# A change to a kernel

A Trainium2 kernel in raw Bass. Each change is traced through the code before it is run; then its result is given, and at the end why.

## The inputs

From the reference program:

~~~python
D_MODEL = 1024
BATCH = 1
SEQ = 512
DEPTH = 1
RET_HEADS = 4
RET_QK_DIM = 128
RET_V_DIM = 256
MLSTM_HEADS = 4
MLSTM_QK_DIM = 128
MLSTM_V_DIM = 256
CONV_WIDTH = 4
CHUNK = 128
ROPE_BASE = 10000.0
N_GROUPS = 4
EXPERTS_PER_GROUP = 8
N_EXPERTS = N_GROUPS * EXPERTS_PER_GROUP
TOP_K = 2
D_EXPERT = 512
MOE_BLOCK = 128
NORM_EPS = 1e-6
RET_QK = RET_HEADS * RET_QK_DIM
RET_V = RET_HEADS * RET_V_DIM
M_QK = MLSTM_HEADS * MLSTM_QK_DIM
M_V = MLSTM_HEADS * MLSTM_V_DIM
IN_SPLITS = (RET_QK, RET_QK, RET_V, RET_V, M_QK, M_QK, M_V, M_V, MLSTM_HEADS, MLSTM_HEADS, D_MODEL, D_MODEL)
D_IN = RET_QK * 2 + RET_V * 2 + M_QK * 2 + M_V * 2 + MLSTM_HEADS * 2 + D_MODEL * 2
kernel_name = "hybrid_retention_mlstm_hmoe"
_drawn_inputs = setup_inputs
def setup_inputs(seed: int = 0) -> dict:
    key = jax.random.key(seed)
    ks = jax.random.split(key, 24)
    L, D = DEPTH, D_MODEL
    def nrm(k, shape, scale):
        return jax.random.normal(k, shape, jnp.float32) * scale
    return {
        "x": nrm(ks[0], (BATCH, SEQ, D), 1.0),
        "norm_mix_w": 1.0 + nrm(ks[1], (L, D), 0.02),
        "w_in": nrm(ks[2], (L, D, D_IN), D ** -0.5),
        "ret_gn_w": 1.0 + nrm(ks[3], (L, RET_V), 0.02),
        "w_ret_branch": nrm(ks[4], (L, RET_V, D), RET_V ** -0.5),
        "mlstm_conv_w": nrm(ks[5], (L, CONV_WIDTH, 1, 2 * M_QK), CONV_WIDTH ** -0.5),
        "mlstm_conv_b": nrm(ks[6], (L, 2 * M_QK), 0.01),
        "b_igate": nrm(ks[7], (L, MLSTM_HEADS), 0.1),
        "b_fgate": jnp.linspace(3.0, 6.0, MLSTM_HEADS, dtype=jnp.float32)[None, :] + nrm(ks[8], (L, MLSTM_HEADS), 0.1),
        "mlstm_gn_w": 1.0 + nrm(ks[9], (L, M_V), 0.02),
        "w_mlstm_branch": nrm(ks[10], (L, M_V, D), M_V ** -0.5),
        "w_out": nrm(ks[11], (L, D, D), D ** -0.5),
        "norm_ffn_w": 1.0 + nrm(ks[12], (L, D), 0.02),
        "w_group": nrm(ks[13], (L, D, N_GROUPS), D ** -0.5),
        "b_group": nrm(ks[14], (L, N_GROUPS), 0.01),
        "w_expert_router": nrm(ks[15], (L, D, N_EXPERTS), D ** -0.5),
        "b_expert_router": nrm(ks[16], (L, N_EXPERTS), 0.01),
        "w_gate": nrm(ks[17], (L, N_EXPERTS, D, D_EXPERT), D ** -0.5),
        "w_up": nrm(ks[18], (L, N_EXPERTS, D, D_EXPERT), D ** -0.5),
        "w_down": nrm(ks[19], (L, N_EXPERTS, D_EXPERT, D), D_EXPERT ** -0.5),
        "norm_final_w": 1.0 + nrm(ks[20], (D,), 0.02),
    }
def setup_inputs(seed=0):
    import zlib
    import numpy as np
    out = dict(_drawn_inputs(seed))
    spreads = {}
    factors = {'ret_gn_w': 16.858,
     'mlstm_conv_b': 4.263,
     'b_igate': 64.0,
     'mlstm_gn_w': 10.724,
     'b_group': 16.979,
     'b_expert_router': 14.912,
     'norm_final_w': 8.726,
     'norm_ffn_w': 5.019}
    for name, (base, spread) in spreads.items():
        noise = np.random.default_rng([zlib.crc32(name.encode()), seed]).standard_normal(out[name].shape)
        drawn = base * np.exp(spread * noise) if base else spread * noise
        out[name] = jnp.asarray(drawn.astype(out[name].dtype))
    for name, factor in factors.items():
        out[name] = (out[name] * factor).astype(out[name].dtype)
    return out
~~~

## The kernel

This version passes the check below. Parts that the changes do not touch are left out, as marked.

~~~python
import concourse.bass as bass
from concourse import mybir
from contextlib import ExitStack
F32 = mybir.dt.float32
F32R = mybir.dt.float32r
F16 = mybir.dt.float16
I32 = mybir.dt.int32
ALU = mybir.AluOpType
ACT = mybir.ActivationFunctionType
AX = mybir.AxisListType
P = 128
T = 512
D = 1024
TT = T // P
KD = D // P
H = 4
DK = 128
DV = 256
# ... lines 19 to 31 left out
B_RQ, B_RK, B_RV, B_MQ, B_MK, B_MV, B_RG, B_GR, B_GM, B_MO, B_WR, B_WM, B_WO = 0, 1, 2, 4, 5, 6, 8, 10, 12, 14, 16, 18, 20
# ... lines 33 to 67 left out
def hybrid_block(nc, x, norm_mix_w, w_in, ret_gn_w, w_ret, conv_w, conv_b, b_i, b_f, mlstm_gn_w, w_mlstm, w_out,
                 norm_ffn_w, w_group, b_group, w_router, b_router, w_gate, w_up, w_down, norm_final_w, consts, out):
    ctx = ExitStack()
    with ctx:
# ... lines 72 to 74 left out
        def sem(name):
            return ctx.enter_context(nc.semaphore(name))
# ... lines 77 to 83 left out
        rkn = at("rkn", 56, [P, TT, 512])
# ... lines 85 to 96 left out
        selh = at("selh", 92.25, [H, H * P])
        rsg = at("rsg", 80, [P, 4, 512])
        mrg = at("mrg", 80, [P, KD, T])
        raw_moe = [at(f"raw_moe{s}", k, [P, 4, 512]) for s, k in
                   enumerate([64, 72, 0, 8, 16, 24, 80, 88, 32, 40, 48, 56, 96, 104, 112, 120, 144.5, 152.5])]
# ... lines 102 to 107 left out
        h2T = at("h2T", 144.5, [P, KD, T])
        irow = at("irow", 160.5, [P, T])
# ... lines 110 to 114 left out
        grow = at("grow", 174.5, [H, 5, T])
        gbc = at("gbc", 184.5, [P, H, T])
        mqT = at("mqT", 168.5, [P, H, T])
        mkT = at("mkT", 176.5, [P, H, T])
        sgm = at("sgm", 168.5, [P, KD, T])
# ... lines 120 to 124 left out
        hot = at("hot", 182.5, [P, T], F32R)
# ... lines 126 to 135 left out
        def small(name, shape, dt=F32):
            n = 1
            for s in shape[1:]:
                n *= s
            t = at(name, Small.top, shape, dt)
            Small.top += -(-n * 4 // 32) * 32 / KB
            return t
        vrow = at("vrow", 188.5, [64, P])
        wgr = at("wgr", 189, [P, KD, 2 * H])
        vcol = small("vcol", [P, 64])
        bif = small("bif", [H, 2])
        stat = small("stat", [P, 4, 16])
        rret = small("rret", [P, 16])
# ... lines 149 to 154 stand in the diff
        over = Small.top - 2 * P * 4 / KB
        wk = small("wk", [P, 2, P])
        what = at("what", over, [P, 2, TT, NE], F16)
        lg = at("lg", over + 1, [P, TT, 36])
        iot = at("iot", 188.5, [P, CAP])
        at16 = at("at16", 188.75, [P, 2, TT, CAP], F16)
        slotw = small("slotw", [P, 2, TT])
        cnt = small("cnt", [1, 2], I32)
        tok_tab = small("tok_tab", [P, PAIRS], I32)
        slot_tab = small("slot_tab", [P, PAIRS, 3])
        now = small("now", [P, 3])
        nwc = small("nwc", [P, KD])
        pos = small("pos", [P, 2, TT])
        tok_now = small("tok_now", [P, 1], I32)
        onesq = small("onesq", [P, P])
        ones16 = at("ones16", Small.top, [P, P], F16)
        before16 = at("before16", Small.top + 0.25, [P, P], F16)
        hot16 = at("hot16", Small.top + 0.5, [P, TT * NE], F16)
        rsq = small("rsq", [P, DV])
        assert base + Small.top * KB <= nc.sbuf_usable_end, (base + Small.top * KB, nc.sbuf_usable_end)
# ... lines 175 to 180 stand in the diff
        raw_in = [sem(f"raw_in{s}") for s in range(MIX_RAW)]
        moe_in = [sem(f"moe_in{s}") for s in range(MOE_RAW)]
        wh_ok, wl_ok = sem("heads_ready"), sem("tails_ready")
        pair_used = sem("pairs_used")
        full = [sem(f"bank_full{i}") for i in range(4)]
        free = [sem(f"bank_free{i}") for i in range(4)]
        v_own, a_own, p_own = sem("vector_own"), sem("scalar_own"), sem("pool_own")
        sq_ok, var_ok, root_ok = sem("squares"), sem("variance"), sem("root")
        vT, vC, zero_ok = sem("vectors_turned"), sem("vector_columns"), sem("memsets")
        xs_ok = [sem("x_scaled_even"), sem("x_scaled_odd")]
        at_ok = sem("slots_ready")
        it_ok, wrt_ok = sem("slot_numbers_ready"), sem("router_weights_ready")
        hT_ps, hTh_ok, hTl_ok = sem("h_turned"), sem("h_heads"), sem("h_tails")
        gwh_ok, gwl_ok, g_ps, grow_a = sem("gate_w_heads"), sem("gate_w_tails"), sem("gates_in_psum"), sem("gate_rows_copied")
# ... lines 195 to 202 stand in the diff
        conv_a, conv_v, conv_s, mqk_ok, wq_ok = (sem(n) for n in (
            "conv_first_tap", "conv_taps", "conv_sigmoid", "mqk_ready", "weighted_q_ready"))
        m_s, m_st, m_wk, m_o, m_rc, m_C, m_h = (sem(n) for n in (
            "ml_scores", "ml_weighted", "ml_keys", "ml_products", "ml_denominator", "ml_state", "ml_out"))
        rg_s, ret_ok, mo_v, hm_ok = sem("rgate_sigmoid"), sem("ret_gated"), sem("ml_gated"), sem("ml_normed")
        tr_ps, tr_h, tr_l = sem("out_turned"), sem("out_heads"), sem("out_tails")
        mg_ok, mgh_ok, mgl_ok = sem("merged"), sem("merged_heads"), sem("merged_tails")
        h2T_ps, h2T_v, h2T_a = (sem(n) for n in ("stream_turned", "turned_by_vector", "turned_by_scalar"))
        lg_ps, e1_in, e1_ok, e2_in, e2_ok, hot_in, pos_ps, hot_ok, tab_ps, tab_ok, cnt_ok = (sem(n) for n in (
            "logits", "group_exponents", "group_exps", "expert_exponents", "expert_exps", "routed", "positions",
            "one_hot_ready", "table_in_psum", "table_ready", "counts_ready"))
        gat, ww_ok, wt_ps, wt_ok, tok_c, now_ok = (sem(n) for n in (
            "gathered", "weights_by_expert", "weights_in_psum", "weight_table_ready", "token_column", "pair_columns"))
        xT_ps, xT_ok, first_used = sem("pair_x_turned"), sem("pair_x_copied"), sem("first_chunks_used")
        g_f, u_f, y_f = sem("gate_full"), sem("up_full"), [sem("y_full_left"), sem("y_full_right")]
        sg_ok, q_ok, h_ok, ht_ps, hf_ok = (sem(n) for n in ("gate_sigmoid", "silu_ready", "inner_ready", "inner_turned", "inner_copied"))
        yh_ok, yl_ok, oh_ok, c_ps, c_add = (sem(n) for n in ("y_heads", "y_tails", "token_hot", "combined", "combined_added"))
        fc_ps, fadd, fin_ok, out_in = (sem(n) for n in ("last_combined", "last_added", "out_ready", "out_stored"))
        pe_past, pool_past, sp_past = sem("tensor_past_waits"), sem("pool_past_waits"), sem("sync_past_waits")
# ... lines 222 to 241 left out
        def _(sp):
            for t in range(TT):
                sp.dma_start(xt[:, t, :], x[0][t * P:(t + 1) * P, :]).then_inc(x_in[t], 16)
            sp.dma_start(kc[:, :], consts[:, 0:K_SELH]).then_inc(c_in, 16)
            sp.dma_start(selh[:, :], consts[0:H, K_SELH:K_END]).then_inc(c_in, 16)
# ... lines 247 to 268 left out
            for n in range(MIX_RAW, 2 * BLOCKS):
                if n == 2 * B_WM + 2:
# ... lines 271 to 277 left out
                    sp.dma_start(brt[:, 0:NG], b_group[0:1, :].to_broadcast([P, NG])).then_inc(br_in, 16)
                    sp.dma_start(brt[:, NG:36], b_router[0:1, :].to_broadcast([P, NE])).then_inc(br_in, 16)
# ... lines 280 to 329 left out
            sp.dma_start(wfin, norm_final_w.rearrange("(a d) -> a d", a=1).to_broadcast([P, D])).then_inc(wf_in, 16)
# ... lines 331 to 335 left out
            most = sp.value_load(cnt[0:1, 0:1], min_val=0, max_val=T)
# ... lines 337 to 347 left out
        def _(pe):
            def turn(o, i, k=P):
                return nc.tensor.transpose(o, i, kc[0:k, K_IDENT:K_IDENT + k])
            pe.wait_ge(c_in, 32)
            pe.wait_ge(v_in, 80)
            turn(cb[:, 3, 0:64], vrow[:, :], 64).then_inc(vT, 1)
            for t in range(TT):
# ... lines 355 to 357 left out
                for k in range(KD):
                    m = turn((pj, cb)[k // 4][:, k % 4, t * P:(t + 1) * P], xs0[:, t, k * P:(k + 1) * P])
                    if t == TT - 1:
                        m.then_inc(hT_ps, 1)
            def mix_half(b, j, half, ah, al):
                s = j % RING
# ... lines 364 to 370 stand in the diff
                    cols = slice(i * P, (i + 1) * P)
                    for kk in range(2):
                        k = 2 * j + kk
# ... lines 374 to 377 left out
                        for n, (lhsT, rhs) in enumerate(ops):
# ... lines 379 to 381 left out
                    elif i == 3:
                        m.then_inc(pair_used, 1)
            def ret_scores(c, h):
                i, cs = 4 * c + h, slice(c * P, (c + 1) * P)
# ... lines 386 to 392 stand in the diff
            def ret_products(c, h):
                i, cs, hv = 4 * c + h, slice(c * P, (c + 1) * P), slice(h * DV, (h + 1) * DV)
                pe.wait_ge(r_st, i + 1)
                m = nc.tensor.matmul(cb[:, i % 2, P:P + DV], st[:, i % 2, :], rvo[:, c, hv], start=True, stop=c == 0)
                if c > 0:
                    pe.wait_ge(r_R, i - 3)
                    m = nc.tensor.matmul(cb[:, i % 2, P:P + DV], rqT[:, h, cs], Rst[:, h, :], start=False, stop=True)
                if c < TT - 1:
                    if i >= 2:
                        pe.wait_ge(r_R, i - 1)
                    m = nc.tensor.matmul(cb[:, 2 + i % 2, 0:DV], rkn[:, c, h * P:(h + 1) * P], rvo[:, c, hv], start=True, stop=True)
                m.then_inc(r_o, 1)
            def ml_scores(c, h):
                i, cs = 4 * c + h, slice(c * P, (c + 1) * P)
# ... lines 407 to 410 left out
                elif i >= 2:
                    pe.wait_ge(m_h, i - 1)
                    pe.wait_ge(m_C, min(i - 1, 12))
                nc.tensor.matmul(cb[:, i % 2, 0:P], mkT[:, h, cs], mqT[:, h, cs], start=True, stop=True)
                turn(cb[:, 2 + i % 2, 0:P], mkT[:, h, cs]).then_inc(m_s, 1)
            def ml_products(c, h):
                i, cs = 4 * c + h, slice(c * P, (c + 1) * P)
                pe.wait_ge(m_st, i + 1)
                m = nc.tensor.matmul(cb[:, i % 2, P:P + DA], st[:, i % 2, :], mva[:, c, h, :], start=True, stop=c == 0)
                if c > 0:
                    pe.wait_ge(m_C, i - 3)
                    pe.wait_ge(wq_ok, H)
                    m = nc.tensor.matmul(cb[:, i % 2, P:P + DA], gbc[:, h, cs], Cst[:, h, :], start=False, stop=True)
# ... lines 424 to 427 left out
            def turn_out(n, src):
# ... lines 429 to 431 left out
                elif n >= 4:
                    pe.wait_ge(tr_l, n - 3)
                if n in (8, 12):
                    pe.wait_ge(hm_ok, (n - 4) // 4)
# ... lines 436 to 441 stand in the diff
                    pe.wait_ge(gwl_ok, 2)
                    for k in range(KD):
# ... lines 444 to 460 stand in the diff
                    pe.wait_ge(tr_l, 2 * KD)
                for j in range(4):
                    if b == B_WO:
# ... lines 464 to 467 left out
                    if B_RG <= b < B_GM:
                        ml_scores(b - B_RG, j)
                    if b in (B_GM, B_GM + 1):
# ... lines 471 to 476 stand in the diff
                        if j == 3:
                            pe.wait_ge(grow_a, 2)
# ... lines 479 to 495 stand in the diff
                        ml_products(b - B_RG, j)
            def turn_stream(t):
                pe.wait_ge(free[t], BLOCKS)
                for half in range(2):
                    bank = cb[:, 2 * t + half, :] if t < 2 else pj[:, 2 * t + half - TT, :]
                    for k in range(4):
                        m = turn(bank[:, k * P:(k + 1) * P], x2[:, t, 512 * half + k:512 * (half + 1):4])
# ... lines 503 to 524 left out
            def turn_x(N, part):
# ... lines 526 to 528 left out
                for k in range(4):
                    m = turn(cb[:, part, k * P:(k + 1) * P], xg[:, 512 * part + k:512 * (part + 1):4])
# ... lines 531 to 583 left out
            def last_pair(r):
                n = PAIRS - 1
                N = r * PAIRS + n
# ... lines 587 to 596 left out
            def moe_round(r):
# ... lines 598 to 628 left out
                def pair(i, n):
                    N = N0 + i * LOOP_PAIRS + n
# ... lines 631 to 650 left out
            most = pe.value_load(cnt[0:1, 0:1], min_val=0, max_val=T)
# ... lines 652 to 656 left out
            N = extra * PAIRS + (PAIRS - 1)
# ... lines 658 to 667 left out
        def _(act):
            chain = [0]
            def own(ins):
                chain[0] += 1
                ins.then_inc(a_own, 1)
                act.wait_ge(a_own, chain[0])
            def mix_head(q):
                n = q // 2
                act.wait_ge(raw_in[n % MIX_RAW], 16 * (n // MIX_RAW + 1))
                if q >= RING:
                    wait_mix_pair(act, q - RING)
                nc.scalar.activation(wh[:, q % RING, :, :], raw_mix[n % MIX_RAW][:, 2 * (q % 2):2 * (q % 2) + 2, :], ACT.Copy).then_inc(wh_ok, 1)
# ... lines 680 to 685 stand in the diff
            root(0, TT)
            act.wait_ge(v_own, RSTD_STEPS)
            for t in (1, 3):
                nc.scalar.activation(xs0[:, t, :], xt[:, t, :], ACT.Copy, scale=stat[:, 2, t:t + 1]).then_inc(xs_ok[1], 1)
# ... lines 690 to 698 left out
            act.wait_ge(zero_ok, 3)
            for a in range(2):
                nc.scalar.activation(wgh[:, :, 32 * a:32 * a + H], wgr[:, :, H * a:H * a + H], ACT.Copy).then_inc(gwh_ok, 1)
            def bank_copy(b, i, dst):
                act.wait_ge(full[i], b + 1)
                nc.scalar.activation(dst, pj[:, i, :], ACT.Copy).then_inc(free[i], 1)
            def ret_output(i):
# ... lines 706 to 710 left out
                nc.scalar.activation(rvo[:, c, h * DV:(h + 1) * DV], cb[:, i % 2, P:P + DV], ACT.Copy).then_inc(r_out, 1)
            def ml_output(i):
                c, h = divmod(i, 4)
                act.wait_ge(m_rc, i + 1)
                nc.scalar.activation(mva[:, c, h, 0:DV], cb[:, i % 2, P:P + DV], ACT.Copy, scale=rden[:, i % 2:i % 2 + 1]).then_inc(m_h, 1)
# ... lines 716 to 720 left out
            for b in range(BLOCKS + 1):
                p = b - 1
                for i in range(4):
                    if p == B_RQ:
                        bank_copy(p, i, rqn[:, i, :])
                    if p == B_RK:
                        bank_copy(p, i, rkn[:, i, :])
                    if p in (B_RV, B_RV + 1):
                        bank_copy(p, i, rvo[:, i, 512 * (p - B_RV):512 * (p - B_RV + 1)])
                    if p in (B_MQ, B_MK):
                        if p == B_MQ and i == 0:
                            act.wait_ge(zero_ok, 3)
# ... lines 733 to 735 left out
                    if p in (B_MV, B_MV + 1):
                        h0 = 2 * (p - B_MV)
                        act.wait_ge(full[i], p + 1)
                        nc.scalar.activation(mva[:, i, h0:h0 + 2, 0:DV], pj[:, i, :].rearrange("p (h v) -> p h v", h=2), ACT.Copy).then_inc(free[i], 1)
# ... lines 740 to 759 left out
                    if p in (B_WM, B_WM + 1):
# ... lines 761 to 764 left out
                        nc.scalar.activation(mrgTh[:, ct, :], mrg[:, ct, :], ACT.Copy).then_inc(mgh_ok, 1)
                if b == BLOCKS:
                    break
                if b == B_RV:
                    act.wait_ge(g_ps, 1)
                    nc.scalar.activation(grow[:, 0, :], cb[0:H, 3, :], ACT.Identity, bias=bif[:, 0:1]).then_inc(grow_a, 1)
                    nc.scalar.activation(grow[:, 1, :], cb[32:32 + H, 3, :], ACT.Copy).then_inc(grow_a, 1)
                    act.wait_ge(f_abs, 1)
                    own(nc.scalar.activation(grow[:, 2, :], grow[:, 2, :], ACT.Exp, scale=-1.0))
                    nc.scalar.activation(grow[:, 2, :], grow[:, 2, :], ACT.Ln, bias=1.0).then_inc(f_log, 1)
                if b == B_MQ:
                    act.wait_ge(gex_in, 1)
                    nc.scalar.activation(gex[:, :, :], gex[:, :, :], ACT.Exp).then_inc(gex_ok, 1)
# ... lines 778 to 780 left out
                for j in range(4):
# ... lines 782 to 787 left out
                        ml_output(i - 1)
                    if q + LEAD < MIX_PAIRS:
                        mix_head(q + LEAD)
# ... lines 791 to 799 stand in the diff
                        for c in range(TT):
                            m = nc.scalar.activation(gbc[:, j, c * P:(c + 1) * P], gbc[:, j, c * P:(c + 1) * P], ACT.Exp, scale=-1.0,
                                                     bias=gcol[:, 3, 4 * j + c:4 * j + c + 1])
                        m.then_inc(wint_ok, 1)
                    if b in (B_MQ + 1, B_MK + 1):
# ... lines 805 to 807 left out
                        nc.scalar.activation(dst[:, j, :], convx[:, j, 3:3 + T], ACT.Identity, scale=vcol[:, 56 + n:57 + n], bias=vcol[:, 24 + n:25 + n]).then_inc(conv_a, 1)
# ... lines 809 to 812 left out
                    if B_RG <= b < B_GM:
# ... lines 814 to 817 left out
                        nc.scalar.activation(wk[:, i % 2, :], cb[:, 2 + i % 2, 0:P], ACT.Copy, scale=gex[:, 1, i:i + 1]).then_inc(m_wk, 1)
# ... lines 819 to 838 left out
            def stream_copy(t):
                act.wait_ge(h2T_ps, 2 * t + 2)
                bank = cb[:, 2 * t + 1, :] if t < 2 else pj[:, 2 * t + 1 - TT, :]
                nc.scalar.activation(h2T[:, 4:8, t * P:(t + 1) * P], bank.rearrange("p (k n) -> p k n", k=4), ACT.Copy).then_inc(h2T_a, 1)
# ... lines 843 to 857 left out
            def pair(N, last=False, first=False):
# ... lines 859 to 864 left out
                nc.scalar.activation(hf[:, :, :].rearrange("p f n -> p (f n)"), cb[:, 1, :], ACT.Copy).then_inc(hf_ok, 1)
                if not first:
                    act.wait_ge(c_ps, N * 8)
                for c in range(2):
                    act.wait_ge(y_f[c], N * 2 + 2)
                    nc.scalar.activation(yh[:, c * 512:(c + 1) * 512], pj[:, 2 + c, :], ACT.Copy, scale=now[:, 1:2]).then_inc(yh_ok, 1)
# ... lines 871 to 894 left out
        def _(dve):
            chain = [0]
            def own(ins):
                chain[0] += 1
                ins.then_inc(v_own, 1)
                dve.wait_ge(v_own, chain[0])
            V = nc.vector
            def mix_tail(q):
                dve.wait_ge(wh_ok, q + 1)
                n = q // 2
                V.tensor_tensor(wl[:, q % RING, :, :], raw_mix[n % MIX_RAW][:, 2 * (q % 2):2 * (q % 2) + 2, :],
                                wh[:, q % RING, :, :].bitcast(F32), ALU.subtract).then_inc(wl_ok, 1)
            def rstd(n, squares, width, dim, c=0):
                v, s, y, z = (stat[:, a, c:c + width] for a in range(4))
                V.tensor_scalar(v, squares, 1.0 / dim, EPS, ALU.mult, ALU.add).then_inc(var_ok, 1)
# ... lines 910 to 926 left out
            for k in range(KD):
                dve.wait_ge(hTh_ok, k + 1)
                V.scalar_tensor_tensor(hTl[:, k, :], (pj, cb)[k // 4][:, k % 4, :], vcol[:, k:k + 1], hTh[:, k, :].bitcast(F32), ALU.mult, ALU.subtract).then_inc(hTl_ok, 1)
                if k == 5:
                    mix_tail(2)
            for a in range(2):
                dve.wait_ge(gwh_ok, a + 1)
                V.tensor_tensor(wgl[:, :, 32 * a:32 * a + H], wgr[:, :, H * a:H * a + H], wgh[:, :, 32 * a:32 * a + H].bitcast(F32), ALU.subtract).then_inc(gwl_ok, 1)
            def rq_turned(t):
                dve.wait_ge(rqT_ps, t + 1)
                V.tensor_tensor(rqT[:, :, t * P:(t + 1) * P], cb[:, t, :].rearrange("p (h l) -> p h l", h=H),
                                kc[:, K_QDEC:K_QDEC + H * P].rearrange("p (h l) -> p h l", h=H), ALU.mult).then_inc(rqT_ok, 1)
# ... lines 939 to 941 left out
            def ret_state(i):
# ... lines 943 to 948 left out
                else:
                    V.scalar_tensor_tensor(Rst[:, h, :], Rst[:, h, :], GAMMA[h] ** P, cb[:, 2 + i % 2, 0:DV], ALU.mult, ALU.add).then_inc(r_R, 1)
# ... lines 951 to 954 left out
            def ml_state(i):
# ... lines 956 to 960 left out
                own(V.tensor_scalar(tmp, den, -1.0, gex[:, 0, i:i + 1], ALU.mult, ALU.max))
# ... lines 962 to 965 left out
                elif c < TT - 1:
                    V.scalar_tensor_tensor(Cst[:, h, :], Cst[:, h, :], gex[:, 2, i:i + 1], cb[:, 2 + i % 2, P:P + DA], ALU.mult, ALU.add).then_inc(m_C, 1)
            def merged_tail(ct):
                dve.wait_ge(mgh_ok, ct + 1)
                V.tensor_tensor(mrgTl[:, ct, :], mrg[:, ct, :], mrgTh[:, ct, :].bitcast(F32), ALU.subtract).then_inc(mgl_ok, 1)
            def out_tail(n):
# ... lines 972 to 977 stand in the diff
                    if p in (B_RG, B_RG + 1):
                        n = 4 * (p - B_RG) + i
                        dve.wait_ge(rg_s, n + 1)
# ... lines 981 to 994 left out
                    if p in (B_WO, B_WO + 1):
                        half = slice(512 * (p - B_WO), 512 * (p - B_WO + 1))
# ... lines 997 to 999 left out
                        V.tensor_tensor(x2[:, i, half], pj[:, i, :], x2[:, i, half], ALU.add).then_inc(free[i], 1)
                if p in (B_WM, B_WM + 1):
                    for i in range(4):
                        ct = 4 * (p - B_WM) + i
                        dve.wait_ge(free[i], p + 1)
                        V.tensor_tensor(mrg[:, ct, :], mrg[:, ct, :], sgm[:, ct, :], ALU.add).then_inc(mg_ok, 1)
# ... lines 1006 to 1010 left out
                if b == B_WO + 1:
                    dve.wait_ge(br_in, 128)
                    V.tensor_tensor(wrt[:, :, :], wrt[:, :, :], nwc[:, :].unsqueeze(2).to_broadcast([P, KD, 36]), ALU.mult).then_inc(wrt_ok, 1)
                if b == B_RV:
# ... lines 1015 to 1043 stand in the diff
                    own(V.tensor_copy(rret[:, :], stat[:, 2, :]))
                    dve.wait_ge(gex_ok, 1)
                for j in range(4):
                    q = 4 * b + j
                    i = 4 * (b - B_MQ) + j
                    if 0 < i < 16:
                        ret_state(i - 1)
# ... lines 1051 to 1063 stand in the diff
                        m.then_inc(dt_in, 1)
                    if B_MQ <= b < B_RG:
                        ret_masked(4 * (b - B_MQ) + j)
                    if b in (B_MQ + 1, B_MK + 1):
# ... lines 1068 to 1070 left out
                        for tap in range(3):
                            m = V.scalar_tensor_tensor(dst, convx[:, j, tap:tap + T], vcol[:, 32 + 8 * tap + n:33 + 8 * tap + n], dst, ALU.mult, ALU.add)
# ... lines 1073 to 1077 left out
                    if b == B_MV + 1:
                        if j == 0:
                            dve.wait_ge(mqk_ok, 8)
                        dve.wait_ge(wint_ok, j + 1)
                        V.tensor_tensor(gbc[:, j, :], gbc[:, j, :], mqT[:, j, :], ALU.mult).then_inc(wq_ok, 1)
                    if B_RG <= b < B_GM:
                        if b == B_RG and j == 0:
                            dve.wait_ge(dt_ok, H)
# ... lines 1086 to 1090 left out
                    if p in (B_RG, B_RG + 1):
                        dve.wait_ge(free[j], p + 1)
                        for a in range(2):
                            h = 2 * (p - B_RG) + a
                            V.scalar_tensor_tensor(rvo[:, j, h * DV:(h + 1) * DV], rvo[:, j, h * DV:(h + 1) * DV], rret[:, 4 * j + h:4 * j + h + 1],
# ... lines 1096 to 1105 left out
                if b == B_RV:
                    rq_turned(3)
# ... lines 1108 to 1131 left out
            V.tensor_tensor(tiles(5, NG), gl, gmax.unsqueeze(2).to_broadcast([P, TT, NG]), ALU.subtract).then_inc(e1_in, 1)
# ... lines 1133 to 1141 left out
            V.tensor_tensor(rt[:, 6, 0:TT], m2, m1, ALU.subtract).then_inc(e2_in, 1)
            first_best(el, m2, NE, 2, 4)
            V.tensor_tensor(hot16[:, :], rt[:, 1, :], rt[:, 2, :], ALU.add).then_inc(hot_in, 1)
# ... lines 1145 to 1171 left out
            def add(N, groups):
                for g in groups:
# ... lines 1174 to 1176 left out
                    V.tensor_tensor(part, part, cb[:, 2 + g % 2, :], ALU.add).then_inc(c_add, 1)
# ... lines 1178 to 1182 left out
            def pair(N, first=False, last=False, bare=False):
# ... lines 1184 to 1202 left out
                for c in range(2):
                    dve.wait_ge(yh_ok, N * 2 + (c + 1))
                    V.scalar_tensor_tensor(yl[:, c * 512:(c + 1) * 512], pj[:, 2 + c, :], now[:, 1:2], yh[:, c * 512:(c + 1) * 512].bitcast(F32),
                                           ALU.mult, ALU.subtract).then_inc(yl_ok, 1)
            def moe_round(r):
                N0 = r * PAIRS
                if not isinstance(r, int):
# ... lines 1210 to 1212 left out
                    V.tensor_scalar(iot[:, :], iot[:, :], float(CAP), None, ALU.add).then_inc(it_ok, 1)
# ... lines 1214 to 1223 left out
                V.tensor_scalar(tok_tab[:, :], cb[:, 2, 0:PAIRS], float(NO_TOKEN), None, ALU.add).then_inc(tab_ok, 1)
# ... lines 1225 to 1244 left out
            pair(extra * PAIRS + (PAIRS - 1), last=True)
            dve.wait_ge(wf_in, 16)
            for g in range(8):
# ... lines 1248 to 1250 left out
                V.tensor_tensor(part, part, (cb[:, 2, :], cb[:, 3, :], pj[:, 0, :], pj[:, 1, :])[g % 4], ALU.add).then_inc(fadd, 1)
# ... lines 1252 to 1257 left out
        def _(pool):
            pool.memset(onesq[:, :], 1.0).then_inc(zero_ok, 1)
            pool.wait_ge(hTl_ok, KD)
            pool.memset(wgh[:, :, :].bitcast(F32), 0.0).then_inc(zero_ok, 1)
            pool.memset(convx[:, :, 0:3], 0.0)
            pool.memset(mva[:, :, :, DV:DA], 1.0)
            pool.memset(wgl[:, :, :].bitcast(F32), 0.0).then_inc(zero_ok, 1)
            chain = [0]
            def own(ins):
                chain[0] += 1
                ins.then_inc(p_own, 1)
                pool.wait_ge(p_own, chain[0])
            def rotate(t, src, done):
                if done:
                    pool.wait_ge(rope_ok, done)
                xx = src[:, t, :].rearrange("p (h a d) -> p h a d", h=H, a=2)
                cos = kc[:, K_COS + 64 * t:K_COS + 64 * (t + 1)].unsqueeze(1)
                sin = kc[:, K_SIN + 64 * t:K_SIN + 64 * (t + 1)].unsqueeze(1).to_broadcast([P, H, 64])
                a_ = rtmp[:, 0, :].rearrange("p (h a d) -> p h a d", h=H, a=2)
                b_ = rtmp[:, 1, :].rearrange("p (h a d) -> p h a d", h=H, a=2)
                nc.gpsimd.tensor_tensor(rtmp[:, 0, :].rearrange("p (g d) -> p g d", d=64), src[:, t, :].rearrange("p (g d) -> p g d", d=64),
                                cos.to_broadcast([P, 2 * H, 64]), ALU.mult)
                nc.gpsimd.tensor_tensor(b_[:, :, 0, :], xx[:, :, 1, :], sin, ALU.mult)
                own(nc.gpsimd.tensor_tensor(b_[:, :, 1, :], xx[:, :, 0, :], sin, ALU.mult))
                nc.gpsimd.tensor_tensor(xx[:, :, 0, :], a_[:, :, 0, :], b_[:, :, 0, :], ALU.subtract)
                last = nc.gpsimd.tensor_tensor(xx[:, :, 1, :], a_[:, :, 1, :], b_[:, :, 1, :], ALU.add)
                return last
            pool.wait_ge(c_in, 32)
            for t in range(TT):
                pool.wait_ge(free[t], B_RQ + 1)
                rotate(t, rqn, t).then_inc(rope_ok, 1)
            for t in range(TT):
                pool.wait_ge(free[t], B_RK + 1)
# ... lines 1291 to 1296 stand in the diff
            pool.wait_ge(zero_ok, 4)
            def gather(N, n, copies=0):
                if not isinstance(N, int) or N > 0:
# ... lines 1300 to 1308 left out
                pool.indirect_dma_start(xg[:, :], None, x_dram, bass.IndirectOffsetOnAxis(ap=column, axis=0),
                                        bounds_check=T - 1, oob_is_err=False).then_inc(gat, 16)
            def columns(N, n):
# ... lines 1312 to 1314 left out
                col = slice(n, n + 1) if isinstance(n, int) else bass.ds(n, 1)
                pool.tensor_copy(now[:, :].unsqueeze(1), slot_tab[:, col, :]).then_inc(now_ok, 1)
# ... lines 1317 to 1330 left out
            most = pool.value_load(cnt[0:1, 0:1], min_val=0, max_val=T)
# ... lines 1332 to 1381 left out
~~~

## The check

Each version is built for the chip and then run in the instruction-level simulator with its race detector on. The run must end, and the outputs must be finite and agree with the reference within bounds. A version can fail by a data race, a semaphore race, a deadlock, NaN or inf, wrong values, a read of memory that it has not written, or a refusal by the build. The simulator fills memory that was never written with NaN and refuses most reads of bytes that still belong to an earlier tile.

## Change 1, to the kernel above

~~~diff
--- before.py
+++ after.py
@@ -149,6 +149,7 @@
         ssq = small("ssq", [P, 16])
         mprev = small("mprev", [H, TT + 1])
         gcol = small("gcol", [P, 5, 16])
+        gmix = small("gmix", [H, 2, H, TT])
         gex = small("gex", [P, 3, 16])
         rden = small("rden", [P, 2])
         st = small("st", [P, 2, P])
@@ -175,6 +176,7 @@
         pj = ctx.enter_context(nc.psum_tensor("pj", [P, 4, 512], F32))
         cb = ctx.enter_context(nc.psum_tensor("cb", [P, 4, 512], F32))
         x_dram = nc.dram_tensor("x_scratch", [T, D], F32).ap()
+        g_dram = nc.dram_tensor("g_scratch", [1, H, T], F32).ap()
         c_in, v_in, wg_in, br_in, xr_in, ir_in, wf_in, st_in = (sem(n) for n in (
             "consts_in", "vectors_in", "gate_w_in", "router_in", "x_again_in", "token_row_in", "final_row_in", "stream_in_dram"))
         x_in = [sem(f"x_in{t}") for t in range(TT)]
@@ -195,8 +197,8 @@
         f_abs, f_log, grow_ok, gtiny, gcol_ok = (sem(n) for n in (
             "forget_abs", "forget_log", "gate_rows_ready", "gate_columns_in_psum", "gate_columns_ready"))
         gex_in, gex_ok = sem("gate_exponents"), sem("gate_exps")
-        gb_ps, gb_ok, dt_in, dt_ok, wint_ok = (sem(n) for n in (
-            "G_broadcast", "G_copied", "decay_exponents", "decay_ready", "inter_weight_ready"))
+        gd_out, gb_in, gmix_ok, dt_in, dt_ok, wint_ok = (sem(n) for n in (
+            "G_in_dram", "G_broadcast_in", "G_by_head", "decay_exponents", "decay_ready", "inter_weight_ready"))
         rope_ok, rqT_ps, rqT_ok, rkT_ps, rkT_ok = (sem(n) for n in (
             "rotated", "rq_turned", "rqT_ready", "rk_turned", "rkT_ready"))
         r_s, r_st, r_o, r_out, r_R = (sem(n) for n in ("ret_scores", "ret_masked", "ret_products", "ret_out", "ret_state"))
@@ -364,7 +366,9 @@
                 if half == 0:
                     pe.wait_ge(wl_ok, 4 * b + j + 1)
                     if b == 0:
-                        pe.wait_ge(hTl_ok, max(2 * j + 2, 4))
+                        pe.wait_ge(hTl_ok, 2 * j + 2)
+                elif b == 0 and j == 0:
+                    pe.wait_ge(hTl_ok, 4)
                 for i in (2 * half, 2 * half + 1):
                     if j == 0 and b > 0:
                         pe.wait_ge(free[i], b)
@@ -386,7 +390,6 @@
                 if i == 0:
                     pe.wait_ge(rqT_ok, TT)
                     pe.wait_ge(rkT_ok, TT)
-                    pe.wait_ge(gb_ok, H)
                 elif i >= 2:
                     pe.wait_ge(r_out, i - 1)
                 nc.tensor.matmul(cb[:, i % 2, 0:P], rkT[:, h, cs], rqT[:, h, cs], start=True, stop=True).then_inc(r_s, 1)
@@ -436,6 +439,16 @@
                 for t in range(TT):
                     m = turn(cb[:, n % 4, t * P:(t + 1) * P], src(t, n % KD))
                 m.then_inc(tr_ps, 1)
+            def gate_columns(a):
+                if a == 0:
+                    pe.wait_ge(grow_ok, 1)
+                    pe.wait_ge(rqT_ok, TT)
+                for c in range(TT):
+                    turn(cb[:, 3, a * 16 + c * 4:a * 16 + c * 4 + 4], grow[:, (3, 2, 4)[a], c * P:(c + 1) * P], H)
+                if a == 2:
+                    pe.wait_ge(gmix_ok, 1)
+                    nc.tensor.matmul(cb[:, 3, 48:80], onesq[0:H, :], gmix[:, :, :, :].rearrange("k a h c -> k (a h c)"),
+                                     start=True, stop=True).then_inc(gtiny, 1)
             for b in range(BLOCKS):
                 act = (hTh, hTl) if b < B_WR else (retTh, retTl) if b < B_WM else (mixTh, mixTl) if b < B_WO else (mrgTh, mrgTl)
                 if b == B_RK:
@@ -444,17 +457,6 @@
                         for n, (w_, a_) in enumerate(((wgh, hTh), (wgh, hTl), (wgl, hTh))):
                             m = nc.tensor.matmul(cb[:, 3, :], w_[:, k, :], a_[:, k, :], start=k == 0 and n == 0, stop=k == KD - 1 and n == 2)
                     m.then_inc(g_ps, 1)
-                if b == B_RV + 1:
-                    pe.wait_ge(grow_ok, 1)
-                    pe.wait_ge(rqT_ok, TT)
-                    for a in range(3):
-                        for c in range(TT):
-                            turn(cb[:, 3, a * 16 + c * 4:a * 16 + c * 4 + 4], grow[:, (3, 2, 4)[a], c * P:(c + 1) * P], H)
-                    for h in range(H):
-                        sel = selh[:, h * P:(h + 1) * P]
-                        nc.tensor.matmul(cb[:, 3, 48 + 4 * h:52 + 4 * h], sel, mprev[:, 0:TT], start=True, stop=True)
-                        m = nc.tensor.matmul(cb[:, 3, 64 + 4 * h:68 + 4 * h], sel, grow[:, 4, P - 1:T:P], start=True, stop=True)
-                    m.then_inc(gtiny, 1)
                 if b == B_WR:
                     pe.wait_ge(tr_l, KD)
                 if b == B_WM:
@@ -471,6 +473,17 @@
                         turn_out(4 * (b - B_GM) + j, lambda t, n: rvo[:, t, n * P:(n + 1) * P])
                     if b in (B_WR, B_WR + 1):
                         turn_out(8 + 4 * (b - B_WR) + j, lambda t, n: mva[:, t, n // 2, (n % 2) * P:(n % 2 + 1) * P])
+                    if b == B_RV + 1:
+                        pe.wait_ge(rope_ok, TT + j + 1)
+                        if j == 0:
+                            pe.wait_ge(rqT_ok, 1)
+                        if j == 3:
+                            pe.wait_ge(gcol_ok, 1)
+                        for h in range(H):
+                            m = turn(cb[:, j, h * P:(h + 1) * P], rkn[:, j, h * P:(h + 1) * P])
+                        m.then_inc(rkT_ps, 1)
+                        if j in (1, 2):
+                            gate_columns(2 * j - 2)
                     mix_half(b, j, 1, *act)
                     if b == B_RV:
                         pe.wait_ge(rope_ok, j + 1)
@@ -479,17 +492,8 @@
                         for h in range(H):
                             m = turn(cb[:, j, h * P:(h + 1) * P], rqn[:, j, h * P:(h + 1) * P])
                         m.then_inc(rqT_ps, 1)
-                    if b == B_RV + 1:
-                        pe.wait_ge(rope_ok, TT + j + 1)
-                        if j == 3:
-                            pe.wait_ge(gcol_ok, 1)
-                        for h in range(H):
-                            m = turn(cb[:, j, h * P:(h + 1) * P], rkn[:, j, h * P:(h + 1) * P])
-                        m.then_inc(rkT_ps, 1)
-                        for h in ((), (0,), (1,), (2, 3))[j]:
-                            pe.wait_ge(rkT_ok, h + 1)
-                            nc.tensor.matmul(cb[:, h, :], selh[:, h * P:(h + 1) * P], grow[:, 4, :],
-                                             start=True, stop=True).then_inc(gb_ps, 1)
+                    if b == B_RV + 1 and j == 1:
+                        gate_columns(1)
                     if B_MQ <= b < B_RG:
                         ret_products(b - B_MQ, j)
                     if B_RG <= b < B_GM:
@@ -680,6 +684,8 @@
             def root(n, width, c=0):
                 act.wait_ge(var_ok, n + 1)
                 nc.scalar.activation(stat[:, 1, c:c + width], stat[:, 0, c:c + width], ACT.Sqrt).then_inc(root_ok, 1)
+            act.wait_ge(zero_ok, 1)
+            nc.scalar.activation(rret[:, 0:1], onesq[:, 0:1], ACT.Sqrt)
             for t in range(TT):
                 act.wait_ge(x_in[t], 16)
                 nc.scalar.activation(rvo[:, t, :], xt[:, t, :], ACT.Square, accum_out=ssq[:, t:t + 1]).then_inc(sq_ok, 1)
@@ -791,9 +797,6 @@
                     if b == B_RV + 1:
                         act.wait_ge(rkT_ps, j + 1)
                         nc.scalar.activation(rkT[:, :, j * P:(j + 1) * P], cb[:, j, :].rearrange("p (h l) -> p h l", h=H), ACT.Copy).then_inc(rkT_ok, 1)
-                        for h in ((), (0,), (1,), (2, 3))[j]:
-                            act.wait_ge(gb_ps, h + 1)
-                            nc.scalar.activation(gbc[:, h, :], cb[:, h, :], ACT.Copy).then_inc(gb_ok, 1)
                     if b == B_MQ:
                         act.wait_ge(dt_in, j + 1)
                         nc.scalar.activation(dT[:, j, :], dT[:, j, :], ACT.Exp, scale=-1.0).then_inc(dt_ok, 1)
@@ -972,6 +975,37 @@
                 dve.wait_ge(tr_h, n + 1)
                 V.scalar_tensor_tensor((retTl, mixTl)[n // KD][:, n % KD, :], cb[:, n % 4, :], vcol[:, 8 + n:9 + n],
                                        (retTh, mixTh)[n // KD][:, n % KD, :].bitcast(F32), ALU.mult, ALU.subtract).then_inc(tr_l, 1)
+            def forget_sums():
+                dve.wait_ge(f_log, 1)
+                own(V.scalar_tensor_tensor(grow[:, 1, :], grow[:, 1, :], 0.0, grow[:, 2, :], ALU.min, ALU.subtract))
+                for c in range(TT):
+                    cs = slice(c * P, (c + 1) * P)
+                    m = V.tensor_tensor_scan(grow[:, 2, cs], onesq[0:H, :], grow[:, 1, cs], 0.0, ALU.mult, ALU.add)
+                own(m)
+                own(V.tensor_tensor(grow[:, 3, :], grow[:, 0, :], grow[:, 2, :], ALU.subtract))
+                own(V.memset(mprev[:, 0:1], 0.0))
+            def running_max(c):
+                cs, end = slice(c * P, (c + 1) * P), (c + 1) * P - 1
+                own(V.tensor_tensor_scan(grow[:, 4, cs], grow[:, 3, cs], grow[:, 3, cs], mprev[:, c:c + 1], ALU.max, ALU.max))
+                m = V.tensor_tensor(mprev[:, c + 1:c + 2], grow[:, 2, end:end + 1], grow[:, 4, end:end + 1], ALU.add)
+                if c < TT - 1:
+                    own(m)
+                else:
+                    m.then_inc(grow_ok, 1)
+            def by_head():
+                mask = selh[:, 0:H * P:P].unsqueeze(2).to_broadcast([H, H, TT])
+                for a, v in enumerate((mprev[:, 0:TT], grow[:, 4, P - 1:T:P])):
+                    m = V.tensor_tensor(gmix[:, a, :, :], v.unsqueeze(1).to_broadcast([H, H, TT]), mask, ALU.mult)
+                m.then_inc(gmix_ok, 1)
+            def gate_exponents():
+                dve.wait_ge(gtiny, 1)
+                V.tensor_copy(gcol[:, :, :], cb[:, 3, 0:80].rearrange("p (a n) -> p a n", a=5)).then_inc(gcol_ok, 1)
+                dve.wait_ge(gcol_ok, 1)
+                last = gcol[:, 4, :].rearrange("p (h c) -> p c h", h=H)
+                V.scalar_tensor_tensor(gex[:, 0, :], gcol[:, 1, :], -1.0, gcol[:, 2, :], ALU.mult, ALU.subtract)
+                V.tensor_tensor(gex[:, 1, :].rearrange("p (c h) -> p c h", h=H), gcol[:, 0, :].rearrange("p (c h) -> p c h", h=H), last, ALU.subtract)
+                V.tensor_tensor(gex[:, 2, :].rearrange("p (c h) -> p c h", h=H), gcol[:, 3, :].rearrange("p (h c) -> p c h", h=H), last, ALU.subtract).then_inc(gex_in, 1)
+            dve.wait_ge(c_in, 32)
             for b in range(BLOCKS + 1):
                 p = b - 1
                 for i in range(4):
@@ -1015,29 +1049,6 @@
                     dve.wait_ge(grow_a, 2)
                     own(V.tensor_scalar(grow[:, 1, :], grow[:, 1, :], bif[:, 1:2], None, ALU.add))
                     V.scalar_tensor_tensor(grow[:, 2, :], grow[:, 1, :], -1.0, grow[:, 1, :], ALU.mult, ALU.max).then_inc(f_abs, 1)
-                    dve.wait_ge(f_log, 1)
-                    own(V.scalar_tensor_tensor(grow[:, 1, :], grow[:, 1, :], 0.0, grow[:, 2, :], ALU.min, ALU.subtract))
-                    for c in range(TT):
-                        cs = slice(c * P, (c + 1) * P)
-                        m = V.tensor_tensor_scan(grow[:, 2, cs], onesq[0:H, :], grow[:, 1, cs], 0.0, ALU.mult, ALU.add)
-                    own(m)
-                    own(V.tensor_tensor(grow[:, 3, :], grow[:, 0, :], grow[:, 2, :], ALU.subtract))
-                    own(V.memset(mprev[:, 0:1], 0.0))
-                    for c in range(TT):
-                        cs, end = slice(c * P, (c + 1) * P), (c + 1) * P - 1
-                        own(V.tensor_tensor_scan(grow[:, 4, cs], grow[:, 3, cs], grow[:, 3, cs], mprev[:, c:c + 1], ALU.max, ALU.max))
-                        m = V.tensor_tensor(mprev[:, c + 1:c + 2], grow[:, 2, end:end + 1], grow[:, 4, end:end + 1], ALU.add)
-                        if c < TT - 1:
-                            own(m)
-                    m.then_inc(grow_ok, 1)
-                if b == B_RV + 1:
-                    dve.wait_ge(gtiny, 1)
-                    V.tensor_copy(gcol[:, :, :], cb[:, 3, 0:80].rearrange("p (a n) -> p a n", a=5)).then_inc(gcol_ok, 1)
-                    dve.wait_ge(gcol_ok, 1)
-                    last = gcol[:, 4, :].rearrange("p (h c) -> p c h", h=H)
-                    V.scalar_tensor_tensor(gex[:, 0, :], gcol[:, 1, :], -1.0, gcol[:, 2, :], ALU.mult, ALU.subtract)
-                    V.tensor_tensor(gex[:, 1, :].rearrange("p (c h) -> p c h", h=H), gcol[:, 0, :].rearrange("p (c h) -> p c h", h=H), last, ALU.subtract)
-                    V.tensor_tensor(gex[:, 2, :].rearrange("p (c h) -> p c h", h=H), gcol[:, 3, :].rearrange("p (h c) -> p c h", h=H), last, ALU.subtract).then_inc(gex_in, 1)
                 if b == B_RG:
                     dve.wait_ge(r_out, 16)
                     rstd(1, ssq[:, :], 16, DV)
@@ -1051,13 +1062,24 @@
                     i = 4 * (b - B_RG) + j
                     if 0 < i < 17:
                         ml_state(i - 1)
+                    if b == B_RV + 1 and j == 3:
+                        gate_exponents()
                     if q + LEAD < MIX_PAIRS:
                         mix_tail(q + LEAD)
                     if b == B_RV:
-                        if j >= 1:
+                        if j == 0:
+                            forget_sums()
+                        if j in (1, 2):
+                            running_max(2 * j - 2)
                             rq_turned(j - 1)
+                            running_max(2 * j - 1)
+                        if j == 2:
+                            by_head()
+                        if j == 3:
+                            rq_turned(2)
                     if b == B_MQ:
-                        dve.wait_ge(gb_ok, j + 1)
+                        if j == 0:
+                            dve.wait_ge(gb_in, 16)
                         for c in range(TT):
                             m = V.scalar_tensor_tensor(dT[:, j, c * P:(c + 1) * P], gbc[:, j, c * P:(c + 1) * P], gcol[:, 0, 4 * c + j:4 * c + j + 1],
                                                        kc[:, K_NOTYET:K_NOTYET + P], ALU.subtract, ALU.add)
@@ -1291,6 +1313,10 @@
                 own(rotate(t, rkn, TT + t))
                 kk = rkn[:, t, :].rearrange("p (h d) -> p h d", h=H)
                 nc.gpsimd.tensor_tensor(kk, kk, kc[:, K_KDEC:K_KDEC + H].unsqueeze(2).to_broadcast([P, H, DK]), ALU.mult).then_inc(rope_ok, 1)
+            pool.wait_ge(grow_ok, 1)
+            pool.dma_start(g_dram[0], grow[:, 4, :]).then_inc(gd_out, 16)
+            pool.wait_ge(gd_out, 16)
+            pool.dma_start(gbc[:, :, :], g_dram.to_broadcast([P, H, T])).then_inc(gb_in, 16)
             pool.wait_ge(lg_ps, 1)
             pool.memset(xg[:, :], 0.0).then_inc(zero_ok, 1)
             pool.wait_ge(st_in, 16 * TT)
~~~

### Trace

1. The hunks, in order.
   - `gmix` [H,2,H,TT], 32 fp32 = 128 bytes a partition; DRAM `g_dram` [1,H,T].
   - Semaphores `gb_ps`, `gb_ok` go; `gd_out`, `gb_in`, `gmix_ok` come.
   - `mix_half` at b=0 waits `hTl_ok` 2j+2, with 4 at half 1 of j=0.
   - `ret_scores` drops `gb_ok`.
   - `gate_columns(a)` replaces the gate block at the top of `B_RV + 1`; it writes cb bank 3.
   - The `rkn` turns move ahead of `mix_half(b, j, 1)`; the G broadcast matmuls and their ScalarE copies go.
   - ScalarE gains an early Sqrt into `rret[:, 0:1]`.
   - VectorE's gate work becomes functions spread over j of `B_RV` and `B_RV + 1`; it gains a `c_in` wait; `B_MQ` waits `gb_in`.
   - GpSimd sends `grow[:, 4, :]` to DRAM and back, broadcast, into `gbc`.

2. `mix_half`, b=0. Is a pj bank overwritten before VectorE has read the turned h in it? `hTl` k reads pj bank k for k=0..3. Half 0 at j=0 writes banks 0 and 1 and uses k=0,1: `hTl_ok` 2. Half 1 writes banks 2 and 3: `hTl_ok` 4. At j=1, k=2,3 need 4, which is 2j+2; at j=3 the wait is 8. `hTh` is covered too, since each tail waits `hTh_ok, k + 1`. Closed by `pe.wait_ge(hTl_ok, 4)`.

3. `ret_scores` without `gb_ok`. The only reads it protected were the removed copies from cb banks 0 to 3. The remaining readers of cb are `rq_turned` and the rkT copies, covered by `rqT_ok, TT` and `rkT_ok, TT`, plus the gate columns in bank 3, covered by `gcol_ok` at j=3.

4. `gate_columns` arithmetic. Transposes fill columns 0..47; one matmul fills 48..79 with index 48 + 16a + 4h + c, the old layout. `mask` takes `selh[k, h*P]`, one where k equals h, so summing over 4 partitions with `onesq[0:H, :]` gives the value of head h. Both operands are fp32 on partitions 0..3. A `first_mm` there clears bits and not the data, as the Trainium skill's PSUM page states, so columns 0..47 stay. `gmix` is written by `by_head` and guarded by `gmix_ok`; `selh` by VectorE's `c_in, 32`.

5. VectorE same-engine chains. `running_max(c)` reads `mprev[:, c]`, written and owned in the previous call or by the owned memset. `by_head` reads `mprev[:, 0:4]` and `grow` row 4, all owned; the unowned last write is `mprev[:, 4]`, unread there. The number of `own` calls is unchanged.

6. Can the new order hang? VectorE at `B_RV + 1`, j=3 waits `gtiny`, given by TensorE at j=2; TensorE at j=3 waits `gcol_ok` only after its half 0, whose tail was issued earlier. TensorE at j=1 waits `grow_ok` and `rqT_ok, TT`, which VectorE produces inside `B_RV`, needing only the `B_RV` turns. No cycle appears in the printed lines.

7. DRAM round trip. `grow_ok` precedes the store, `gd_out, 16` precedes the load, and VectorE waits `gb_in, 16` before reading `gbc`. Row 4 of `grow` lies at 182.5..184.5 KiB, inside `mkT`, written later at `B_MK + 1`; ScalarE passes `dt_in` at `B_MQ`, which follows `gb_in`, so the store's read is finished. Each semaphore serves one DMA. Closed.

8. Early Sqrt. `onesq` is written before `zero_ok` 1; `rret` is rewritten much later by VectorE, after ScalarE's later signals. `zero_ok` rises only from GpSimd, in order. The 128-byte shift stays ahead of `st`, and `over` still lands on `st`, the 1024 bytes before it.

9. The moved `rkn` turns. Each j writes cb bank j, whose previous reader is `rq_turned(j)` on VectorE. The old block at the top of `B_RV + 1` waited `rqT_ok, TT` before any of them; that wait is now inside `gate_columns(0)`, which runs at j=1 after that trip's turn.
   - j=0: `pe.wait_ge(rqT_ok, 1)`; bank 0 has been read.
   - j=1: waits are `rope_ok` 6 and those of `mix_half(b, 1, 0)`. `rqT_ok` is known only to be 1. Bank 1 needs 2.
   - j=2 and j=3: after `rqT_ok, TT`.

10. Does another wait order bank 1 at j=1? `mix_half` waits `wl_ok` 4b+j+1 = 4·B_RV + 6, thus tail number 4·B_RV + 5. With B_RV = 2 that is tail 13. The loop issues tail q+LEAD at q. LEAD is not printed, but `mix_tail(2)` stands in the prologue, and the main loop starts with tail LEAD at q=0; a LEAD of 2 would issue tail 2 twice and put `wl_ok` out of step with TensorE's count, so LEAD is at least 3. Tail 13 is then issued at q=10 or before, that is at `B_RV`, j=2 or earlier. In j=2 the order is `mix_tail`, `running_max(2)`, `rq_turned(1)`. The tail comes before the read of bank 1, so `wl_ok` does not cover it. The explicit wait at j=0 fits this: tail 12 likewise precedes `rq_turned(0)`.

11. Other routes to that order. `rope_ok` 6 comes from GpSimd, which waits only `free`, `rope_ok`, its own chain and constants before it. `free[i] >= 3` at j=0 comes from ScalarE's copies of `B_RV`; ScalarE's printed dependencies on VectorE there are `f_abs` and `f_log`-side work from before j=0's scans. Heads wait on used pairs, which TensorE signals itself. `rkT_ok` is not awaited there. None follows `rq_turned(1)`. Thus TensorE's transpose into `cb[:, 1, :]` and VectorE's `tensor_tensor` read of `cb[:, 1, :]` are unordered; the Trainium skill's PSUM page also says such access to one bank × quadrant by two engines at once is not arbitrated.

12. Weighing. Values, the DRAM trip and the waits for progress close. The hole is bank 1 of cb at `B_RV + 1`, j=1: `rqT_ok` reaches only 1 in what TensorE has awaited. In time VectorE will probably be well ahead, so values may survive, but a detector that follows ordering should report the pair. Hidden lines 464 to 467 could in principle hold a wait, though nothing printed suggests one. The forecast is a data race on cb bank 1.

Verdict before the run: it fails with a data race (chance of passing: 23 in 100).

### Result

The version failed with a data race.

~~~text
PsumBankConflict: PSUM bank conflict (core 0): PE WRITE(cb) and the earlier DVE READ(cb) both use PSUM bank 5, partitions 0-31, and nothing orders them: the earlier instruction is DVE instruction #50 and engine PE is only synchronized with DVE instructions through #47.
Prior Instruction I-7608 : DVE TensorTensor wait:S[rq_turned]>=2 out=[dt.float32@rqT_54_set+128:[[2048, 128], [512, 4], [1, 128]]] in=[dt.float32@cb_set+512:[[2048, 128], [1, 512]], dt.float32@kc_121_set+896:[[2031, 128], [1, 512]]] op=AluOpType.mult  update:S[rqT_ready]++1
Current Instruction I-1883 :  PE Matmult wait:S[rotated]>=6 out=[dt.float32@cb_set+512:[[2048, 128], [1, 128]]] in=[dt.float32@kc_121_set:[[2031, 128], [1, 128]], dt.float32@rkn_56_set+512:[[2048, 128], [1, 128]]] start_tensor_calc=True stop_tensor_calc=True is_transpose=True tile_size=(128, 128) tile_position=(0, 0) 
~~~

## Trying a fix

Steps 9 to 11 found this fault. DVE #50, waiting `rq_turned` >= 2, is the read in `rq_turned(1)`; the PE write, waiting `rotated` >= 6, is the j=1 `rkn` transpose into bank 1 of `cb`. PE is synchronized only through #47, while `rqT_ok` 2 is required.

~~~diff
--- before.py
+++ after.py
@@ -476,6 +476,6 @@
                     if b == B_RV + 1:
                         pe.wait_ge(rope_ok, TT + j + 1)
-                        if j == 0:
-                            pe.wait_ge(rqT_ok, 1)
+                        if j < 2:
+                            pe.wait_ge(rqT_ok, j + 1)
                         if j == 3:
                             pe.wait_ge(gcol_ok, 1)
~~~

The wait for `rqT_ok` 2 puts the j=1 transpose after `rq_turned(1)`. Its input comes from the `B_RV` turns, already issued, so no cycle arises; j=2 and j=3 follow the wait for TT in `gate_columns(0)`. No semaphore count or space changes. The remaining risk is a fault hidden behind this one, in the `g_dram` trip, the early Sqrt into `rret` or the reused gate memory, whose printed orders seem sound. Chance of passing: 80 in 100.

The patched version passed the check.

The run confirms that waiting for `rqT_ok` 2 at j=1 closes the race, and it shows no fault in the `g_dram` trip or the early Sqrt; the patched version was not run on a chip. The patch cures the fault. TensorE gives up only the freedom to start the j=1 `rkn` turns before `rq_turned(1)` has finished.

## Why change 1 failed

The rule is that two engines using one PSUM bank and quadrant must be ordered. Before the change, `pe.wait_ge(rqT_ok, TT)` stood at the top of `B_RV + 1`, ahead of every `rkn` turn. The Trainium skill's PSUM page says that an overlap raises `PSUM_COLLISION` and mostly gives readers wrong data, and a late read would take the new transposes. A chip run could therefore be harmed, depending on timing; not run.

The trace in hindsight. The forecast of a data race was right. Steps 9 to 11 decided it: bank 1 needs `rqT_ok` 2, only 1 was awaited, and `wl_ok` stops before `rq_turned(1)`.

Step 9 is false in "Each j writes cb bank j, whose previous reader is `rq_turned(j)` on VectorE": at j=3 the previous reader is the `tensor_copy` of `cb[:, 3, 0:80]` into `gcol`, ordered by `gcol_ok, 1`, as step 3 had it. The finding at j=1 stands.

Step 6 is false in "needing only the `B_RV` turns": `grow_ok` also needs ScalarE's `f_log`, for which `forget_sums` waits. ScalarE gives it before its `B_RV` trips, so no cycle follows. Step 11 is false in saying that GpSimd waits only `free`, `rope_ok`, its own chain and constants: `pool.wait_ge(hTl_ok, KD)` is printed ahead of the rotations. VectorE raises that semaphore before its block loop, so it does not cover `rq_turned(1)`.

Step 11's "Heads wait on used pairs" rests on the left-out `wait_mix_pair`; in step 7 the lines that make `dst` `mkT` are also left out. The result settles step 12's doubt about a hidden wait: none orders the pair. The patched version passed, so no second fault lay behind this one in the check.

To carry over. When PSUM writes move ahead of a block that held a full semaphore wait, recompute for each trip which count the writer has then awaited, and check that any other semaphore relied on is raised after the bank's last read.
